# A change to a kernel

A Trainium2 kernel in Tile. Each change is traced through the code before it is run; then its result is given, and at the end why.

## The inputs

From the reference program:

~~~python
D_MODEL = 2048
BATCH = 1
SEQ = 512
DEPTH = 1
N_META = 16
BLOCK_Q = 128
SB_HEADS = 8
SB_HEAD_DIM = 128
SB_WIDTH = SB_HEADS * SB_HEAD_DIM
DIFF_HEADS = 8
DIFF_QK_DIM = 64
DIFF_V_DIM = 2 * DIFF_QK_DIM
DIFF_QK_WIDTH = DIFF_HEADS * 2 * DIFF_QK_DIM
DIFF_WIDTH = DIFF_HEADS * DIFF_V_DIM
MIX_WIDTH = SB_WIDTH + DIFF_WIDTH
IN_SIZES = (SB_WIDTH, SB_WIDTH, SB_WIDTH, SB_WIDTH,
            DIFF_QK_WIDTH, DIFF_QK_WIDTH, DIFF_WIDTH, DIFF_WIDTH)
IN_WIDTH = 4 * SB_WIDTH + 2 * DIFF_QK_WIDTH + 2 * DIFF_WIDTH
ROPE_THETA = 500000.0
ROT_DIM = DIFF_QK_DIM // 4
RMS_EPS = 1e-6
SUBLN_EPS = 1e-5
kernel_name = "hybrid_stickbreak_diffattn_layer"
_drawn_inputs = setup_inputs
def setup_inputs(seed: int = 0) -> dict:
    key = jax.random.key(seed)
    ks = jax.random.split(key, 13)
    f32 = jnp.float32
    x = jax.random.normal(ks[0], (BATCH, SEQ, D_MODEL), f32)
    meta = jax.random.normal(ks[1], (N_META, D_MODEL), f32)
    norm_w = 1.0 + 0.02 * jax.random.normal(ks[2], (DEPTH, D_MODEL), f32)
    w_in = jax.random.normal(ks[3], (DEPTH, D_MODEL, IN_WIDTH), f32) * D_MODEL ** -0.5
    q_norm_w = 1.0 + 0.02 * jax.random.normal(ks[4], (DEPTH, DIFF_QK_DIM), f32)
    k_norm_w = 1.0 + 0.02 * jax.random.normal(ks[5], (DEPTH, DIFF_QK_DIM), f32)
    lambda_q1 = 0.1 * jax.random.normal(ks[6], (DEPTH, DIFF_QK_DIM), f32)
    lambda_k1 = 0.1 * jax.random.normal(ks[7], (DEPTH, DIFF_QK_DIM), f32)
    lambda_q2 = 0.1 * jax.random.normal(ks[8], (DEPTH, DIFF_QK_DIM), f32)
    lambda_k2 = 0.1 * jax.random.normal(ks[9], (DEPTH, DIFF_QK_DIM), f32)
    subln_w = 1.0 + 0.02 * jax.random.normal(ks[10], (DEPTH, DIFF_V_DIM), f32)
    w_out = jax.random.normal(ks[11], (DEPTH, MIX_WIDTH, D_MODEL), f32) * MIX_WIDTH ** -0.5
    return {"x": x, "meta": meta, "norm_w": norm_w, "w_in": w_in,
            "q_norm_w": q_norm_w, "k_norm_w": k_norm_w,
            "lambda_q1": lambda_q1, "lambda_k1": lambda_k1,
            "lambda_q2": lambda_q2, "lambda_k2": lambda_k2,
            "subln_w": subln_w, "w_out": w_out}
def setup_inputs(seed=0):
    import zlib
    import numpy as np
    out = dict(_drawn_inputs(seed))
    spreads = {}
    factors = {'norm_w': 3.761,
     'q_norm_w': 8.0,
     'k_norm_w': 8.0,
     'lambda_q1': 6.971,
     'lambda_k2': 8.0,
     'subln_w': 22.897}
    for name, (base, spread) in spreads.items():
        noise = np.random.default_rng([zlib.crc32(name.encode()), seed]).standard_normal(out[name].shape)
        drawn = base * np.exp(spread * noise) if base else spread * noise
        out[name] = __import__('jax').numpy.asarray(drawn.astype(out[name].dtype))
    for name, factor in factors.items():
        out[name] = (out[name] * factor).astype(out[name].dtype)
    return out
~~~

## The kernel

This version passes the check below. Parts that the changes do not touch are left out, as marked.

~~~python
import math
from contextlib import ExitStack
import numpy as np
import concourse.bacc as bacc
import concourse.bass as bass
import concourse.tile as tile
from concourse import mybir
from concourse.bass_utils import run_bass_kernel_spmd
F32 = mybir.dt.float32
F32R = mybir.dt.float32r
BF16 = mybir.dt.bfloat16
AF = mybir.ActivationFunctionType
ALU = mybir.AluOpType
AX = mybir.AxisListType
P = 128
META = 16
SEQ = 512
T = META + SEQ
QH = SEQ // 2
MH = META // 2
TH = QH + MH
KT = 16
NH = 8
NB = SEQ // P
NKB = 5
H = KT // 2
HO = H - 1
PACE = 0.218
NP = KT - 2 * HO
EPS = 1e-6
# ... lines 31 to 40 left out
M_NW, M_QW, M_KW, M_SW, M_LAM = 0, 16, 17, 18, 19
M_N = 19 + 256
SHUF = [(j + 8) if j < 8 else (j - 8) if j < 16 else j for j in range(32)]
B11, B21, B22, T1, T3, T4, T2 = range(7)
# ... lines 45 to 59 left out
def build(nc, tc, ctx, hT, win, wout, wpl, xT, prm, cst, out):
    V, S, G, PE = nc.vector, nc.scalar, nc.gpsimd, nc.tensor
    hp = tc.high_priority
    cp = ctx.enter_context(tc.tile_pool(name="cp", bufs=1))
    up = ctx.enter_context(tc.tile_pool(name="up", bufs=1))
    wp = ctx.enter_context(tc.tile_pool(name="wp", bufs=1))
    ap_ = ctx.enter_context(tc.tile_pool(name="ap", bufs=1))
    ww = ctx.enter_context(tc.tile_pool(name="ww", bufs=1))
    sp = ctx.enter_context(tc.tile_pool(name="sp", bufs=1))
    pp = ctx.enter_context(tc.tile_pool(name="pp", bufs=2, space=bass.MemoryType.PSUM))
    dp = ctx.enter_context(tc.tile_pool(name="dp", bufs=1, space=bass.MemoryType.DRAM))
    def ps_at(name):
        return pp.tile([P, 1024], F32, tag="at", name=name)
    def ps_pj(name):
        return pp.tile([P, 512], F32, tag="pj", name=name, bufs=4)
    def st_tile(name):
        return ww.tile([P, T], F32, tag="st", name=name, bufs=5)
    def w1_tile(name, dt=F32):
        return ww.tile([P, T], dt, tag="w1", name=name, bufs=2)
    def w3_tile(name, dt=F32):
        return ww.tile([P, T], dt, tag="w3", name=name, bufs=1)
    def sh_tile(name):
        return ww.tile([P, T], F32, tag="sh", name=name)
    half = lambda t: t.rearrange("p (c n) -> p c n", c=2)
    def place(t, c, q):
        return [(t[:, META + c * QH:META + (c + 1) * QH], slice(0, QH))] + (
            [] if q else [(t[:, c * MH:(c + 1) * MH], slice(QH, TH))])
    half_ps = lambda t: t.rearrange("p (c n) -> p c n", c=2)[:, :, :TH]
    def split(hi, lo, src, E=V):
        S.activation(hi, src, AF.Copy)
        E.tensor_tensor(lo, src, hi.bitcast(F32), op=ALU.subtract)
# ... lines 91 to 93 left out
    plan = pairs() + out_pairs()
    last_in = len(pairs()) - 1
    raw = {}
    wops = {}
    QUADS = ("a11", "a21", "a22", "a12")
    LOADS = ("a21","a22","a11","a12")
    def depth(s):
        return H if s <= last_in else HO
    def units(s):
        return slice(0, 4), slice(4, depth(s))
    def w_load(s, which):
        o = s - last_in - 1
        if s == 0:
            t = wp.tile([P, H, P], F32, tag="wr", name=f"wr{s}{which}", bufs=4)
        elif which == "pl":
            t = (cos_t, sin_t)[s % 2][:, :2 * NP * P].rearrange("p (k n) -> p k n", n=P)
            nc.sync.dma_start(t, wpl[o])
        else:
            t = wp.tile([P, H, P], F32, tag="wr", name=f"wr{s}{which}", bufs=4)[:, :depth(s)]
# ... lines 113 to 119 stand in the diff
        n = src.shape[1]
        if spare:
            hi, lo = (pool.tile([P, 4, P], F32R, tag=tag, name=nm + tag)[:, :n] for pool, tag in spare)
        else:
            hi = wp.tile([P, 4, P], F32R, tag="wh", name=nm + "_h", bufs=4)[:, :n]
            lo = wp.tile([P, 4, P], F32R, tag="wl", name=nm + "_l", bufs=4)[:, :n]
        split(hi, lo, src)
        return hi, lo
    SUMS = {"s1": ("a21", "a21", "a22", ALU.add), "s2": ("a11", "a21", "a11", ALU.subtract),
            "s3": ("a21", "a22", "a11", ALU.subtract), "s4": ("a12", "a12", "a11", ALU.subtract)}
    def w_sum(s, which, u):
# ... lines 131 to 150 stand in the diff
                for _, which, _ in STEPS1:
# ... lines 152 to 158 stand in the diff
                if which != "pl" or s > last_in:
                    w_prep(s, which)
                    yield
    ahead = preps()
    ut = [tuple(up.tile([P, 7, TH], F32R, name=f"ut{x}{k}") for x in "hl") for k in range(H)]
    us = [tuple(t.rearrange("p a n -> p (a n)")[:, k * T:(k + 1) * T] for t in ut[HO]) for k in range(NP)]
    def combine(k, x, y, n, E, L=V):
        hl = [t[:, :, :n] for t in ut[k]]
        xs, ys = half(x), half(y)
        E.tensor_tensor(xs[:, 0], xs[:, 1], xs[:, 0], op=ALU.subtract)
        E.tensor_tensor(xs[:, 1], ys[:, 1], xs[:, 1], op=ALU.subtract)
        split(*(t[:, T1:T3 + 1] for t in hl), xs)
# ... lines 171 to 181 stand in the diff
        PE.matmul(o, w[1], u[0], start=False, stop=stop, skip_group_check=more)
    ROWS = ((("a11", "a21"), slice(B11, T2 + 1, T2)), (("a12", "a22"), slice(B21, B22 + 1)))
    def direct(s, k, row, banks, start, stop):
        quads, where = ROWS[row]
        for e, which in enumerate(quads):
            v, *w = wops[s, which][k // 4]
            for c in range(2):
                o = banks[e][c]
                mm(o, [x[:, k - v.start] for x in w], [x[:, where][:, c, :o.shape[1]] for x in ut[k]], start, stop)
    nw = lambda k: pr[:, M_NW + k:M_NW + k + 1]
    ones_in = cp.tile([P, P], F32, name="ident")
    V.memset(ones_in, 1.0 / 2048.0)
    cos_t = cp.tile([P, T], F32, name="cos_t")
    sin_t = cp.tile([P, T], F32, name="sin_t")
    rstd = cp.tile([P, T], F32, name="rstd")
    ps = ps_at("ps_ms")
    msv = half_ps(ps)
    hts = []
    for pool, tag, n in ((ww, "st", 5), (ww, "w1", 2), (ww, "w3", 1), (ww, "sh", 1), (sp, "vh", 1), (sp, "vl", 1)):
        hts += [pool.tile([P, T], F32, tag=tag, name=f"h_{tag}{j}", bufs=n) for j in range(n)]
    for pool, tag in ((sp, "sdk"), (ap_, "a")):
        t = pool.tile([P, 3, T], F32, tag=tag, name="h_" + tag)
        hts += [t[:, j] for j in range(3)]
    order_h = [k + j for k in range(H) for j in (0, H)]
    ht = dict(zip(order_h, hts))
    for which in QUADS:
        w_load(0, which)
# ... lines 209 to 223 stand in the diff
    spare = {"a11": ((sp, "dq0"), (sp, "dq1")), "a21": ((ap_, "ath0"), (ap_, "atl0"))}
    for j, k in enumerate(order_h):
        row, k_ = divmod(k, H)
# ... lines 227 to 233 stand in the diff
        V.scalar_tensor_tensor(lo, half(x), nw(k), hi.bitcast(F32), op0=ALU.mult, op1=ALU.subtract)
        direct(0, k_, row, pj0, j == 0, j == KT - 1)
        g = j % 2
# ... lines 237 to 256 stand in the diff
    nc.sync.dma_start(cols, cst[:, C_COL:C_COL + 8])
    nc.sync.dma_start(cos_t, cst[:, C_COS:C_COS + T])
    nc.sync.dma_start(sin_t, cst[:, C_SIN:C_SIN + T])
    blk64, e0, one128 = cols[:, 0:2], cols[:, 2:3], cols[:, 4:6]
    stage = st_tile("stage")[:, :512]
    nc.sync.dma_start(stage, cst[:, P:640])
    idb = cp.tile([P, P], BF16, name="idb")
    V.tensor_copy(idb, ident)
    msb = cp.tile([P, P], BF16, name="msb")
    V.tensor_copy(msb, stage[:, C_MSB - P:C_MSB])
    mdf = cp.tile([P, P], BF16, name="mdf")
    V.tensor_copy(mdf, stage[:, C_MDF - P:C_MDF])
    ones = cp.tile([P, 8], F32, name="ones")
    one = [ones[:, j:j + 1] for j in range(4)].pop
    ones_t = one()
    V.memset(ones_t, 1.0)
    mhalf = cp.tile([P, 2 * NKB], F32, name="mhalf")
# ... lines 274 to 288 stand in the diff
    rq2 = cp.tile([P, 4], F32, name="rq2")
    rk = cp.tile([P, NKB], F32, name="rk")
    rk2 = cp.tile([P, NKB], F32, name="rk2")
    V.memset(rk, 1.0)
    ps = ps_at("ps_rq")
    for i in range(NB):
        PE.matmul(ps[:, i:i + 1], rstd[:, META + P * i:META + P * (i + 1)], e0, start=True, stop=True)
    for i in range(NKB):
        m = min(P, T - P * i)
        PE.matmul(ps[:m, 4 + i:5 + i], rstd[:, P * i:P * i + m], e0, start=True, stop=True)
    V.tensor_copy(rq, ps[:, 0:4])
    V.tensor_copy(rk[:, 0:4], ps[:, 4:8])
    V.tensor_copy(rk[:META, 4:5], ps[:META, 8:9])
    V.tensor_scalar(rqs, rq, SB_SCALE, None, op0=ALU.mult)
    V.tensor_scalar(nrqs, rq, -SB_SCALE, None, op0=ALU.mult)
    V.tensor_tensor(rq2, rq, rq, op=ALU.mult)
    V.tensor_tensor(rk2, rk, rk, op=ALU.mult)
    nlam = one()
    lt = st_tile("lt")
# ... lines 308 to 312 left out
    V.tensor_tensor(lt, lv[:, :, 0, :], lv[:, :, 1, :], op=ALU.mult)
    V.tensor_reduce(ld, lt, axis=AX.X, op=ALU.add)
    S.activation(le, ld, AF.Exp)
    V.tensor_tensor(nlam, le[:, 1:2], le[:, 0:1], op=ALU.subtract)
    V.tensor_scalar(nlam, nlam, -LAM_INIT, None, op0=ALU.add)
    qw8 = one()
    V.tensor_scalar(qw8, pr[:, M_QW:M_QW + 1], DF_SCALE, None, op0=ALU.mult)
    kw = pr[:, M_KW:M_KW + 1]
    sw8 = one()
    V.tensor_scalar(sw8, pr[:, M_SW:M_SW + 1], 1.0 - LAM_INIT, None, op0=ALU.mult)
    def product(o, ws, b, start=True, stop=True, more=False):
        depth = ws[-1][0].stop
        m = o.shape[1]
        for v, *w in ws:
            for k in range(v.start, v.stop):
                mm(o, [x[:, k - v.start] for x in w], [x[:, b, :m] for x in ut[k]],
                   start and k == 0, stop and k == depth - 1, more)
                yield
    def plain(o, e, c, ws, more):
        m = o.shape[1]
        for k in range(NP):
# ... lines 334 to 340 stand in the diff
            if x not in banks:
                banks[x] = ps_pj(f"pj{s}{x}")[:, :n]
            return banks[x]
        def copied(x):
            t = wp.tile([P, TH], F32, tag="ev", name=f"ev{s}_{x}", bufs=4)[:, :n]
            with hp(offset=600):
                S.activation(t, bank(x), AF.Copy)
            return t
        def add(x, y):
            with hp(offset=600):
                G.tensor_tensor(x, x, y, op=ALU.add)
        def final(x, e, c, y):
            if (s, "pl") in wops:
                yield from plain(bank(x), e, c, wops[s, "pl"], x == "g")
            if base:
                y = base(e, c)
            with hp(offset=600):
                for d, sl in dst(e, c):
                    V.tensor_tensor(d, bank(x)[:, sl], y[:, sl], op=ALU.add)
        if s != last_in:
            w_loads(s + 1)
        m1 = m5 = m7 = u2 = None
        for x, which, b in STEPS if s > 1 else STEPS1:
            more = which == "s2"
            yield from product(bank(x), wops[s, which], b, not more, x in "agd" or s <= last_in, more)
# ... lines 366 to 372 stand in the diff
            elif which == "s3":
# ... lines 374 to 397 stand in the diff
    a_all = ap_.tile([P, 1152 + T], F32, tag="a", name="a_all")
    G.memset(a_all, 0.0)
    a_t = [a_all[:, at_off[i]:at_off[i] + min(P * (i + 2), T)] for i in range(NB)]
    def v_tiles(raw_v, nm):
        G.tensor_tensor(raw_v, raw_v, rstd, op=ALU.mult)
        pt = ps_at(nm + "_pt")
        for b in range(NKB):
            m = min(P, T - b * P)
            PE.transpose(pt[:m, b * P:(b + 1) * P], raw_v[:, b * P:b * P + m], ident)
        vh = sp.tile([P, NKB, P], F32R, tag="vh", name=nm + "_vh")
        vl = sp.tile([P, NKB, P], F32R, tag="vl", name=nm + "_vl")
        pv = pt[:, :NKB * P].rearrange("p (b n) -> p b n", b=NKB)
        split(vh[:, :4], vl[:, :4], pv[:, :4])
        split(vh[:META, 4], vl[:META, 4], pv[:META, 4])
        return vh, vl
    def gate(g, nm, w_tile):
        gf = g[:, META:]
        G.tensor_tensor(gf, gf, rstd[:, META:], op=ALU.mult)
        sg = w_tile(nm + "_sg")[:, :SEQ]
        S.activation(sg, gf, AF.Sigmoid)
        G.tensor_tensor(gf, gf, sg, op=ALU.mult)
        return gf
    def s_views(ps, i):
        n = META + P * (i + 1)
        if n <= 512:
            return n, ps[:, :n], [(ps[:, :max(n, 256)], slice(0, max(n, 256)))], ps[:, n - P:n]
        v = half_ps(ps)
        return n, v, [(v[:, c], slice(c * TH, (c + 1) * TH)) for c in range(2)], v[:, 1, TH - P:]
    def sview(t, i):
        return t if i < 3 else half(t)
    def pv_product(vh, vl, nm, res, gate, tail, last=False):
        starts = [0, 112, 240, 256, 256]
        ops = []
        if last:
            at = [ps_at(f"{nm}_at{j}") for j in range(2)]
        def turned(b):
            i0 = max(b - 1, 0)
            if last:
                pt = (at[0][:, :SEQ], at[1][:, :SEQ], at[1][:, SEQ:])[b % 3]
            else:
                pt = ps_at(f"{nm}_at{b}")[:, :SEQ]
            kk = P if b < 4 else META
            for i in range(i0, NB):
                PE.transpose(pt[:kk, i * P:(i + 1) * P], a_t[i][:, b * P:b * P + kk], ident)
            q0 = starts[b]
            h, l = (ap_.tile([P, SEQ - starts[b % 2]], F32R, tag=f"at{x}{b % 2}",
                             name=f"{nm}_a{x}{b}")[:kk, :SEQ - q0] for x in "hl")
            d = max(i0 * P, q0)
            split(h[:, d - q0:], l[:, d - q0:], pt[:kk, d:])
            if d > q0:
                for t in (h, l):
                    G.memset(t[:, :d - q0].bitcast(F32), 0.0)
            ops.append((b, kk, h, l))
        turned(0)
        yield 1.3
        turned(1)
        yield 2
        po = at[0][:, SEQ:] if last else ps_pj(nm + "_o")
        for n in range(NKB):
            b, kk, h, l = ops[n]
            qs = slice(starts[b], SEQ)
            for n_, (x, y) in enumerate(((vh, h), (vh, l), (vl, h))):
                PE.matmul(po[:, qs], x[:kk, b], y[:kk], start=(b == 0 and n_ == 0),
                          stop=(b == NKB - 1 and n_ == 2))
            if n + 2 < NKB:
                turned(n + 2)
            if n + 2 == NKB - 1 and tail:
                projected.append("a")
            if n == 1 and not tail:
                gs = gate()
            yield 1.1
        while tail and "u" not in projected:
            yield 0.3
        res += [po, gate() if tail else gs]
    mixed_d = [dp.tile([P, SEQ], F32, tag=f"mix{e}", name=f"mixd{e}") for e in range(16)]
    order = mix_order()
# ... lines 474 to 481 left out
        nm = f"sb{hd}"
        yield 0.5
        G.tensor_tensor(rk_, rk_, rstd, op=ALU.mult)
# ... lines 485 to 487 left out
    def sb_head(hd, kst, rv, rq_, rg):
        nm = f"sb{hd}"
        sk = kst[0]
        kh, kl = sk[:, 0], sk[:, 1]
        qh, ql = (sp.tile([P, SEQ], F32R, tag=f"dq{j}", name=f"{nm}_q{j}") for j in range(2))
        split(qh, ql, rq_[:, META:])
        yield 2
        for i in range(NB):
            n, view, spans, diag = s_views(ps_at(f"{nm}_s{i}"), i)
            qs = slice(i * P, (i + 1) * P)
            for j, (o, cs) in enumerate(spans):
                PE.matmul(o, qh[:, qs], kh[:, cs], start=True, stop=False)
                if j == len(spans) - 1:
                    PE.matmul(diag, idb, msb, start=False, stop=False)
                PE.matmul(o, qh[:, qs], kl[:, cs], start=False, stop=False)
                PE.matmul(o, ql[:, qs], kh[:, cs], start=False, stop=True)
            keep = w1_tile(f"{nm}_k{i}")[:, :n]
            beta = w3_tile(f"{nm}_b{i}")[:, :n]
            S.activation(sview(keep, i), view, AF.Sigmoid, scale=nrqs[:, i:i + 1])
            S.activation(sview(beta, i), view, AF.Sigmoid, scale=rqs[:, i:i + 1])
            run = sh_tile(f"{nm}_r{i}")[:, :n]
            V.tensor_tensor_scan(run[:, ::-1], keep[:, ::-1], ones_t.to_broadcast([P, n]), 1.0,
                                 op0=ALU.mult, op1=ALU.mult)
            V.tensor_tensor(a_t[i][:, :n - 1], beta[:, :n - 1], run[:, 1:], op=ALU.mult)
            V.memset(a_t[i][:, n - 1:n], 0.0)
            yield 1.5 if i < 3 else 2.5
        vh, vl = v_tiles(rv, nm)
        yield 1
        res = []
        last = hd == NH - 1
        yield from pv_product(vh, vl, nm, res, lambda: gate(rg[0], nm, w1_tile), hd == NH - 1, last)
        po, gs = res
        V.tensor_tensor(gs, po, gs, op=ALU.mult)
        mixed(hd, gs)
# ... lines 522 to 533 stand in the diff
    def rows_rsqrt(ms, nb, scale, scale2, eps, nm):
        bc = [P, nb, 2]
        m, r = small(nb, nm + "_m"), small(nb, nm + "_r")
        if scale2 is None:
            V.tensor_scalar(m, ms, eps, None, op0=ALU.add)
        else:
            V.tensor_tensor(m, ms, scale2.unsqueeze(2).to_broadcast(bc), op=ALU.mult)
            V.tensor_scalar(m, m, eps, None, op0=ALU.add)
        G.tensor_tensor(r, m, mhalf[:, :2 * nb].rearrange("p (a c) -> p a c", c=2), op=ALU.pow)
        if scale is not None:
            V.tensor_tensor(r, r, scale.unsqueeze(2).to_broadcast(bc), op=ALU.mult)
        return r
    def diff_q(hd, q, qst):
        nm = f"df{hd}"
        qf = q[:, META:]
        qsq = w1_tile(nm + "_qsq")[:, :SEQ]
        S.activation(qsq, qf, AF.Square)
        S.activation(qf, qf, AF.Copy, scale=qw8)
        yield 1.5
        pm = ps_at(nm + "_qm")
# ... lines 554 to 560 stand in the diff
            S.activation(t[h], qf[h], AF.Copy)
            V.tensor_tensor(t[halves[1 - c]], qf[h], t[h].bitcast(F32), op=ALU.subtract)
            qst.append(t)
        qst.append(r)
        yield 4
    def diff_k(hd, k, kst):
        nm = f"df{hd}"
        ksq = w1_tile(nm + "_ksq")
        S.activation(ksq, k, AF.Square)
        S.activation(k, k, AF.Copy, scale=kw)
        yield 1.5
        pm = ps_at(nm + "_km")
        for b in range(NKB):
            m = min(P, T - b * P)
            PE.matmul(pm[:m, 2 * b:2 * b + 2], ksq[:, b * P:b * P + m], blk64, start=True, stop=True)
        mk = small(NKB, nm + "_mk")
        G.memset(mk, 1.0)
        V.tensor_copy(mk[:, :4], pm[:, 0:8].rearrange("p (a c) -> p a c", c=2))
        V.tensor_copy(mk[:META, 4], pm[:META, 8:10])
        r = rows_rsqrt(mk, NKB, rk, rk2, EPS, nm + "_k")
        rd = dp.tile([2, T], F32, tag="rd", name=nm + "_rd", bufs=2)
        for c in range(2):
            nc.sync.dma_start(rd[c:c + 1, :4 * P].rearrange("o (b p) -> p (o b)", p=P), r[:, :4, c])
            nc.sync.dma_start(rd[c:c + 1, 4 * P:].rearrange("o p -> p o"), r[:META, 4:5, c])
# ... lines 585 to 591 stand in the diff
        for c in range(2):
            th, h = dk[:, c], halves[c]
            S.activation(th[h], k[h], AF.Copy)
            V.tensor_tensor(tl[h], k[h], th[h].bitcast(F32), op=ALU.subtract)
            V.tensor_copy(th[halves[1 - c]], th[h].bitcast(F32))
        kst.append(dk)
        yield 1
    def diff_head(hd, kst, rv, rq_, rg):
        nm = f"df{hd}"
        qst = []
        yield from diff_q(hd, rq_, qst)
        rqn = qst.pop()
        dk = kst[0]
        for i in range(NB):
            qs = slice(i * P, (i + 1) * P)
            pts = []
            sums = sp.tile([P, 2], F32, tag="sums", name=f"{nm}_sum{i}", bufs=2)
            for c in range(2):
                n, view, spans, diag = s_views(ps_at(f"{nm}_s{i}{c}"), i)
                for j, (o, cs) in enumerate(spans):
                    PE.matmul(o, qst[c][:, qs], dk[:, c, cs], start=True, stop=False)
                    if j == len(spans) - 1:
                        PE.matmul(diag, idb, mdf, start=False, stop=False)
                    PE.matmul(o, qst[c][halves[c], qs], dk[halves[c], 2, cs], start=False, stop=True)
                mxn = sp.tile([P, 1], F32, tag="mxn", name=f"{nm}_mx{i}{c}", bufs=4)
                V.tensor_reduce(mxn, view, axis=AX.XY if i == 3 else AX.X, op=ALU.max, negate=True)
                V.tensor_tensor(mxn, mxn, rqn[:, i, c:c + 1], op=ALU.mult)
                pt = (w1_tile, w3_tile)[c](f"{nm}_p{i}{c}")[:, :n]
                S.activation(sview(pt, i), view, AF.Exp, bias=mxn, scale=rqn[:, i, c:c + 1],
                             accum_out=sums[:, c:c + 1])
                pts.append(pt)
            rec = sp.tile([P, 2], F32, tag="rec", name=f"{nm}_rec{i}", bufs=2)
            V.reciprocal(rec, sums)
            cf = sp.tile([P, 1], F32, tag="cf", name=f"{nm}_cf{i}", bufs=2)
            V.tensor_tensor(cf, rec[:, 1:2], nlam, op=ALU.mult)
            V.tensor_scalar(pts[0], pts[0], rec[:, 0:1], None, op0=ALU.mult)
            V.scalar_tensor_tensor(a_t[i][:, :n], pts[1], cf, pts[0], op0=ALU.mult, op1=ALU.add)
            yield (2.2, 3.3, 2.5, 4.5)[i]
        vh, vl = v_tiles(rv, nm)
        yield 1
        res = []
        yield from pv_product(vh, vl, nm, res, lambda: gate(rg[0], nm, w3_tile), hd == NH - 1)
        po, gs = res
        osq = w1_tile(nm + "_osq")[:, :SEQ]
        S.activation(osq, po, AF.Square)
        V.tensor_tensor(gs, po, gs, op=ALU.mult)
        yield 2
        pm = ps_at(nm + "_om")
        for i in range(NB):
            PE.matmul(pm[:, 2 * i:2 * i + 2], osq[:, i * P:(i + 1) * P], one128, start=True, stop=True)
        r = rows_rsqrt(pm[:, 0:8].rearrange("p (a c) -> p a c", c=2), NB, None, None, SUB_EPS, nm + "_o")
        rd = dp.tile([1, SEQ], F32, tag="ro", name=nm + "_ro", bufs=2)
        nc.sync.dma_start(rd.rearrange("o (b p) -> p (o b)", p=P), r[:, :, 0])
        bc = w3_tile(nm + "_bo")[:, :SEQ]
        nc.sync.dma_start(bc, rd.to_broadcast([P, SEQ]))
        V.scalar_tensor_tensor(gs, gs, sw8, bc, op0=ALU.mult, op1=ALU.mult)
        mixed(8 + hd, gs)
# ... lines 649 to 674 stand in the diff
            for e in range(2):
                for c in range(2):
                    for d, sl in place(res[e], c, False):
                        with hp(offset=600):
                            S.activation(d, pj0[e][c][:, sl], AF.Copy)
        else:
            for _ in proj_pair(s, lambda e, c: place(res[e], c, False)):
                step(pace)
        early.start((diff_k if plan[s][0] == "d_kv" else sb_keys)(plan[s][1], res[0], kst))
        return res[1]
    def q_pair(s, *paces):
        res = [st_tile(f"o{s}{x}") for x in "ab"]
        for _ in proj_pair(s, lambda e, c: place(res[e], c, True)):
            step(early, *paces)
        early.drain()
        return res
    for s in range(0, last_in + 1, 4):
        hd = plan[s][1]
        kst = []
        v = kv_pair(s, kst)
        q, g = q_pair(s + 1, pace)
        if hd < NH - 1:
            pace.start(diff_head(hd, kst, v, q, [g]))
            kst = []
# ... lines 699 to 704 stand in the diff
            q, kst = g, []
            v = kv_pair(s + 2, kst)
            class Tail(Pace):
                def tick(self, n):
# ... lines 709 to 750 stand in the diff
def constants():
    c = np.zeros((P, C_N), np.float32)
    r = np.arange(P)
    c[:, C_ID:C_ID + P] = np.eye(P)
    c[:, C_MSB:C_MSB + P] = np.where(r[None, :] >= r[:, None], NEG, 0.0)
    c[:, C_MDF:C_MDF + P] = np.where(r[None, :] > r[:, None], NEG, 0.0)
    c[:, C_BLK:C_BLK + P] = np.where(r[None, :] // 64 == r[:, None] // 64, 1.0 / 64.0, 0.0)
    c[:, C_ONE:C_ONE + P] = 1.0 / 128.0
    inv = (np.float32(500000.0) ** (-np.arange(0, 16, 2, dtype=np.float32) / np.float32(16))).astype(np.float32)
    ang = np.arange(T, dtype=np.float32)[None, :] * inv[:, None]
    cos, sin = np.cos(ang).astype(np.float32), np.sin(ang).astype(np.float32)
    c[:, C_COS:C_COS + T] = 1.0
    for b in (0, 64):
        c[b:b + 8, C_COS:C_COS + T] = cos
        c[b + 8:b + 16, C_COS:C_COS + T] = cos
        c[b:b + 8, C_SIN:C_SIN + T] = -sin
        c[b + 8:b + 16, C_SIN:C_SIN + T] = sin
# ... lines 768 to 778 left out
def kernel(x, meta, norm_w, w_in, q_norm_w, k_norm_w, lambda_q1, lambda_k1,
# ... lines 780 to 782 left out
    rows = [x[0, :QH], meta[:MH], x[0, QH:], meta[MH:]]
# ... lines 784 to 789 left out
    wp = np.stack([o4[2 * HO:, :, es, :].transpose(1, 2, 0, 3).reshape(P, 2 * NP, P) for es in oes])
    xT = np.ascontiguousarray(x[0].T.reshape(16, P, SEQ))
# ... lines 792 to 809 left out
~~~

## The check

Each version is built for the chip and then run in the instruction-level simulator with its race detector on. The run must end, and the outputs must be finite and agree with the reference within bounds. A version can fail by a data race, a semaphore race, a deadlock, NaN or inf, wrong values, a read of memory that it has not written, or a refusal by the build. The simulator fills memory that was never written with NaN and refuses most reads of bytes that still belong to an earlier tile. Tile gives a tile its slot at its first write; tiles of one tag take their slots in the order in which the code first writes them, while other ready work may be reordered; a deadlock over slots is found when the kernel is built.

## Change 1, to the kernel above

~~~diff
--- before.py
+++ after.py
@@ -113,7 +113,7 @@
             nc.sync.dma_start(t, (win[s] if o < 0 else wout[o])[QUADS.index(which)])
         raw[s, which] = t
     def w_loads(s):
-        order = QUADS if s in (1, last_in + 1) else LOADS
+        order = QUADS if s in (1, last_in + 2) else LOADS
         for which in () if s == len(plan) else order if s <= last_in else (*order, "pl"):
             w_load(s, which)
     def w_split(src, nm, spare=None):
@@ -131,20 +131,37 @@
         if which in SUMS:
             o, x, y, op = SUMS[which]
             with hp(offset=600):
-                G.tensor_tensor(raw[s, o][:, u], raw[s, x][:, u], raw[s, y][:, u], op=op)
-    def w_prep(s, which, u=None, summed=False, spare=None):
-        for v in units(s) if u is None else (units(s)[u],):
+                (V if (s, which) in () else G).tensor_tensor(raw[s, o][:, u], raw[s, x][:, u], raw[s, y][:, u], op=op)
+    def w_halves(s, u, *which):
+        v = units(s)[u]
+        n = v.stop - v.start
+        if s == 0:
+            ts = [raw[0, x][:, v] for x in which]
+        else:
+            t = wp.tile([P, 2, 4, P], F32, tag="wr", name=f"wr{s}{which[0]}{u}", bufs=4)
+            ts = [t[:, j, :n] for j in range(2)]
+        for t, x in zip(ts, which):
+            nc.sync.dma_start(t, (win[s] if s == 0 else wout[0])[QUADS.index(x)][:, v])
+            raw[s, x, u] = t
+    def w_half(s, which, u, spare=None):
+        with hp(offset=600):
+            v = units(s)[u]
+            wops.setdefault((s, which), []).append((v, *w_split(raw[s, which, u], f"w{s}{which}{v.start}", spare)))
+    def w_prep(s, which, summed=False):
+        for v in units(s):
             if which == "pl":
                 v = slice(0, 2 * NP)
             elif not summed:
                 w_sum(s, which, v)
             src = raw[s, SUMS[which][0] if which in SUMS else which]
             with hp(offset=600):
-                wops.setdefault((s, which), []).append((v, *w_split(src[:, v], f"w{s}{which}{v.start}", spare)))
+                wops.setdefault((s, which), []).append((v, *w_split(src[:, v], f"w{s}{which}{v.start}")))
             if which == "pl":
                 break
     def preps():
         for s in range(1, len(plan)):
+            if s == last_in + 1:
+                continue
             while (s, "a12") not in raw:
                 yield
             if s == 1:
@@ -152,7 +169,7 @@
                     if which == "s3":
                         for v in units(1):
                             w_sum(1, "s2", v)
-                    w_prep(s, which, None, which == "s2")
+                    w_prep(s, which, which == "s2")
                     yield
                 continue
             for which in ("a11", "s1", "s2", "s3", "a12", "pl", "a22", "s4"):
@@ -171,11 +188,6 @@
         E.tensor_tensor(ys[:, 1], ys[:, 1], xs[:, 0], op=ALU.subtract)
         E.tensor_tensor(ys[:, 0], ys[:, 0], ys[:, 1], op=ALU.subtract)
         split(*(t[:, T4:T2 + 1] for t in hl), ys, L)
-    def operands(k, x, y, n, E, L=V):
-        hl = [t[:, :, :n] for t in ut[k]]
-        split(*(t[:, B11] for t in hl), half(x)[:, 0])
-        split(*(t[:, B21:B22 + 1] for t in hl), half(y))
-        combine(k, x, y, n, E, L)
     def mm(o, w, u, start, stop, more=False):
         PE.matmul(o, w[0], u[0], start=start, stop=False, skip_group_check=more)
         PE.matmul(o, w[0], u[1], start=False, stop=False, skip_group_check=more)
@@ -209,15 +221,12 @@
     def h_loads(*ks):
         for k in ks:
             nc.sync.dma_start(ht[k], hT[k])
-    def w_halves(u, *which):
-        for x in which:
-            nc.sync.dma_start(raw[0, x][:, units(0)[u]], win[0, QUADS.index(x)][:, units(0)[u]])
     h_loads(0)
-    w_halves(0, "a11", "a21")
+    w_halves(0, 0, "a11", "a21")
     h_loads(H)
-    w_halves(0, "a12", "a22")
+    w_halves(0, 0, "a12", "a22")
     h_loads(*order_h[2:6])
-    w_halves(1, "a11", "a21", "a12", "a22")
+    w_halves(0, 1, "a11", "a21", "a12", "a22")
     h_loads(*order_h[6:])
     w_loads(1)
     pj0 = [[ps_pj(f"pj0{e}{c}")[:, :TH] for c in range(2)] for e in range(2)]
@@ -227,7 +236,7 @@
         quads, where = ROWS[row]
         if k_ in (0, 4):
             for which in quads:
-                w_prep(0, which, k_ // 4, False, spare.get(which) if k_ else None)
+                w_half(0, which, k_ // 4, spare.get(which) if k_ else None)
         hi, lo = (t[:, where] for t in ut[k_])
         x = ht[k]
         S.activation(hi, half(x), AF.Copy, scale=nw(k))
@@ -237,20 +246,24 @@
         if g == 0:
             acc = (cos_t, rstd)[j // 2 % 2]
         t = sin_t if g else acc
-        S.activation(t, x, AF.Square)
-        if g:
-            G.tensor_tensor(acc, acc, t, op=ALU.add)
-        if g == 2 - 1:
-            for c in range(2):
-                PE.matmul(msv[:, c], ones_in, acc[:, c * TH:(c + 1) * TH], start=(j == g), stop=(j == KT - 1))
-        V.tensor_scalar(x, x, nw(k), None, op0=ALU.mult)
+        with hp(offset=1):
+            S.activation(t, x, AF.Square)
+            if g:
+                (G, G, G, G, G, G, G, G)[j // 2].tensor_tensor(acc, acc, t, op=ALU.add)
+            if g == 2 - 1:
+                for c in range(2):
+                    PE.matmul(msv[:, c], ones_in, acc[:, c * TH:(c + 1) * TH], start=(j == g), stop=(j == KT - 1))
+        if j in (11,12,13,14,15):
+            S.activation(x, x, AF.Copy, scale=nw(k))
+        else:
+            V.tensor_scalar(x, x, nw(k), None, op0=ALU.mult)
         if j >= 4 and row:
             k_ -= 4 // 2
-            combine(k_, ht[k_], ht[k_ + H], TH, (V, G, G, G, G, G, G, G)[k_], (V, V, V, V, V, V, V, V)[k_])
+            combine(k_, ht[k_], ht[k_ + H], TH, (G, G, G, G, V, V, V, V)[k_], (V, V, V, V, V, V, V, V)[k_])
     for _ in range(3):
         next(ahead)
     for k_ in range(H - 4 // 2, H):
-        combine(k_, ht[k_], ht[k_ + H], TH, (V, G, G, G, G, G, G, G)[k_], (V, V, V, V, V, V, V, V)[k_])
+        combine(k_, ht[k_], ht[k_ + H], TH, (G, G, G, G, V, V, V, V)[k_], (V, V, V, V, V, V, V, V)[k_])
     ident = ones_in
     nc.sync.dma_start(ident, cst[:, C_ID:C_ID + P])
     cols = cp.tile([P, 8], F32, name="cols")
@@ -274,15 +287,16 @@
     V.memset(mhalf, -0.5)
     t = w1_tile("rin_t")
     ms = w3_tile("rin_ms")
-    for c in range(2):
-        for dst, sl in place(ms, c, False):
-            V.tensor_scalar(dst, msv[:, c, sl], EPS, None, op0=ALU.add)
-    S.activation(t, ms, AF.Ln)
-    S.activation(rstd, t, AF.Exp, scale=-0.5)
-    G.tensor_tensor(t, rstd, rstd, op=ALU.mult)
-    V.tensor_tensor(t, ms, t, op=ALU.mult)
-    V.tensor_scalar(t, t, -0.5, 1.5, op0=ALU.mult, op1=ALU.add)
-    V.tensor_tensor(rstd, rstd, t, op=ALU.mult)
+    with hp(offset=1):
+        for c in range(2):
+            for dst, sl in place(ms, c, False):
+                V.tensor_scalar(dst, msv[:, c, sl], EPS, None, op0=ALU.add)
+        S.activation(t, ms, AF.Ln)
+        S.activation(rstd, t, AF.Exp, scale=-0.5)
+        G.tensor_tensor(t, rstd, rstd, op=ALU.mult)
+        V.tensor_tensor(t, ms, t, op=ALU.mult)
+        V.tensor_scalar(t, t, -0.5, 1.5, op0=ALU.mult, op1=ALU.add)
+        V.tensor_tensor(rstd, rstd, t, op=ALU.mult)
     rq = cp.tile([P, 4], F32, name="rq")
     rqs = cp.tile([P, 4], F32, name="rqs")
     nrqs = cp.tile([P, 4], F32, name="nrqs")
@@ -334,7 +348,7 @@
             mm(o, [x[:, e * NP + k] for x in ws[0][1:]], [x[:, c * TH:c * TH + m] for x in us[k]],
                False, more or k == NP - 1, more)
             yield
-    def proj_pair(s, dst, base=None, wait=None):
+    def proj_pair(s, dst, base=None):
         n = TH if plan[s][0].endswith("kv") else QH
         banks = {}
         def bank(x):
@@ -366,7 +380,7 @@
             next(ahead, None)
             if which == "a11":
                 m1 = copied(x)
-                if base and not wait:
+                if base:
                     add(base(0, 0), m1)
             elif which == "s1":
                 m5 = copied(x)
@@ -374,24 +388,18 @@
                 m7 = copied(x)
                 if u2 is not None:
                     add(m7, u2)
-                if base and not wait:
+                if base:
                     add(base(1, 0), m7)
             elif which == "s2":
                 u2 = copied(x)
                 add(m5, u2)
                 if s == 1:
                     add(m7, u2)
-                if base and not wait:
+                if base:
                     add(base(0, 1), m5)
                     add(base(1, 1), m5)
-            elif wait is None:
+            else:
                 yield from final(x, *{"b": (0, 0, m1), "e": (0, 1, m5), "c": (1, 0, m7)}[x])
-        if wait:
-            yield from wait()
-            for e, c, m in ((0, 0, m1), (1, 0, m7), (0, 1, m5), (1, 1, m5)):
-                add(base(e, c), m)
-            for x, e, c, y in (("b", 0, 0, m1), ("e", 0, 1, m5), ("c", 1, 0, m7)):
-                yield from final(x, e, c, y)
         yield from final("g", 1, 1, m5)
         next(ahead, None)
     at_off = [0, 256, 640, 1152]
@@ -522,12 +530,12 @@
         yield 1
     lo_half, hi_half = slice(0, 64), slice(64, 128)
     halves = (lo_half, hi_half)
-    def rope(x, ts, nm):
+    def rope(x, ts, nm, A=G, B=G):
         n = ts.stop - ts.start
         sh = sh_tile(nm + "_sh")[:, :n]
         V.stream_shuffle(sh, x, SHUF)
-        G.tensor_tensor(sh, sh, sin_t[:, ts], op=ALU.mult)
-        G.tensor_tensor(x, x, cos_t[:, ts], op=ALU.mult)
+        A.tensor_tensor(sh, sh, sin_t[:, ts], op=ALU.mult)
+        B.tensor_tensor(x, x, cos_t[:, ts], op=ALU.mult)
         V.tensor_tensor(x, x, sh, op=ALU.add)
     def small(nb, nm):
         return sp.tile([P, nb, 2], F32, tag="sm", name=nm, bufs=4)
@@ -554,7 +562,7 @@
         for i in range(NB):
             PE.matmul(pm[:, 2 * i:2 * i + 2], qsq[:, i * P:(i + 1) * P], blk64, start=True, stop=True)
         r = rows_rsqrt(pm[:, 0:8].rearrange("p (a c) -> p a c", c=2), NB, rq, rq2, EPS, nm + "_q")
-        rope(qf, slice(META, T), nm + "_q")
+        rope(qf, slice(META, T), nm + "_q", *((G, G) if hd == 0 else (G, G)))
         for c in range(2):
             t = sp.tile([P, SEQ], F32R, tag=f"dq{c}", name=f"{nm}_qs{c}")
             h = halves[c]
@@ -585,7 +593,7 @@
         bc = w3_tile(nm + "_bc")
         for c in range(2):
             nc.sync.dma_start(bc[halves[c]], rd[c:c + 1, :].to_broadcast([64, T]))
-        rope(k, slice(0, T), nm + "_k")
+        rope(k, slice(0, T), nm + "_k", *((G, G) if hd == 0 else (G, G)))
         V.tensor_tensor(k, k, bc, op=ALU.mult)
         dk = sp.tile([P, 3, T], F32R, tag="sdk", name=nm + "_dk")
         tl = dk[:, 2]
@@ -649,26 +657,31 @@
         yield 1
     class Pace:
         def __init__(self):
-            self.gen, self.left = None, 0.0
+            self.gens, self.left = [], 0.0
         def start(self, gen):
-            self.drain()
-            self.gen, self.left = gen, 0.0
+            if not self.gens:
+                self.left = 0.0
+            self.gens.append(gen)
+            while len(self.gens) > 1:
+                self.left = 0
+                self.tick(0)
         def tick(self, n=1.0):
             self.left -= n
-            while self.gen is not None and self.left <= 0:
-                x = next(self.gen, None)
+            while self.gens and self.left <= 0:
+                x = next(self.gens[0], None)
                 if x is None:
-                    self.gen = None
+                    self.gens.pop(0)
                 else:
                     self.left += x
         def drain(self):
-            while self.gen is not None:
+            while self.gens:
                 self.left = 0
                 self.tick(0)
     pace, early = Pace(), Pace()
+    rate = [1.0]
     def step(*paces):
         for p in paces:
-            p.tick(PACE)
+            p.tick(PACE * rate[0])
     def kv_pair(s, kst):
         res = [st_tile(f"o{s}{x}") for x in "ab"]
         if s == 0:
@@ -699,6 +712,7 @@
             v = kv_pair(s + 2, kst)
             q, g = q_pair(s + 3, pace)
             pace.start(sb_head(hd, kst, v, q, [g]))
+            rate[0] = 1.0
         else:
             gates = [], []
             pace.start(diff_head(hd, kst, v, q, gates[0]))
@@ -709,42 +723,79 @@
                     if "a" in projected:
                         Pace.tick(self, n)
             tail = Tail()
-            tail.gen = sb_head(hd, kst, v, q, gates[1])
+            tail.start(sb_head(hd, kst, v, q, gates[1]))
             for x, t in zip(gates, q_pair(s + 3, pace, tail)):
                 x.append(t)
             projected.append("u")
             pace.drain()
             pace = tail
+    def spread(k, row, x):
+        where = ROWS[row][1]
+        split(*(t[:, where, :QH] for t in ut[k]), half(x))
     def staging(k):
-        if k == 4:
+        kind = "cwwscws"[k]
+        if kind == "c":
             return cos_t[:, :SEQ], sin_t[:, :SEQ]
-        if k == 6:
+        if kind == "s":
             return [st_tile(f"mr{k}{x}")[:, :SEQ] for x in "ab"]
         t = wp.tile([P, 2, SEQ], F32, tag="wr", name=f"mr{k}", bufs=4)
         return t[:, 0], t[:, 1]
+    s = last_in + 1
+    banks = [[ps_pj(f"pj{s}{e}{c}")[:, :QH] for c in range(2)] for e in range(2)]
     pace.tick(0)
+    held = {}
+    def stage(k):
+        held[k] = staging(k)
+        for j in range(2):
+            nc.sync.dma_start(held[k][j], mixed_d[order[k + j * HO]])
+    w_halves(s, 0, "a11", "a21")
+    stage(0)
+    w_halves(s, 0, "a12", "a22")
+    for k in range(1, 4):
+        stage(k)
+    w_halves(s, 1, "a11", "a21")
+    w_halves(s, 1, "a12", "a22")
     for k in range(HO):
-        pace.tick(0)
-        t = staging(k)
-        for j in range(2):
-            nc.sync.dma_start(t[j], mixed_d[order[k + j * HO]])
-        operands(k, *t, QH, (V, G, V, G, G, G, G)[k], (V, V, V, V, V, G, V)[k])
-    w_loads(last_in + 1)
+        for row in range(2):
+            pace.tick(0)
+            if k in (0, 4):
+                for which in ROWS[row][0]:
+                    w_half(s, which, k // 4)
+            spread(k, row, held[k][row])
+            direct(s, k, row, banks, k + row == 0, False)
+            pace.tick(2)
+        for j in (k - 1,) if k < HO - 1 else range(k - 1, HO):
+            if j >= 0:
+                combine(j, *held[j], QH, (V, G, V, G, V, G, G)[j], (V, V, V, V, V, V, V)[j])
+                if j + 4 < HO:
+                    stage(j + 4)
+    w_load(s, "pl")
+    w_loads(s + 1)
     for _ in range(3):
         next(ahead)
-    def last_head():
-        while pace.gen is not None:
-            yield
-    for s in range(last_in + 1, len(plan)):
+    pace.drain()
+    w_prep(s, "pl")
+    rows = plan[s][2:]
+    xr = [st_tile(f"xr{s}_{e}")[:, :SEQ] for e in range(2)]
+    for t, r in zip(xr, rows):
+        nc.sync.dma_start(t, xT[r])
+    for e in range(2):
+        for c in range(2):
+            x = half(xr[e])[:, c]
+            for _ in plain(banks[e][c], e, c, wops[s, "pl"], False):
+                pass
+            with hp(offset=600):
+                V.tensor_tensor(x, banks[e][c], x, op=ALU.add)
+        nc.sync.dma_start(out[rows[e] * P:(rows[e] + 1) * P], xr[e])
+    for s in range(last_in + 2, len(plan)):
         last = s == len(plan) - 1
         rows = plan[s][2:]
         xr = [st_tile(f"xr{s}_{e}")[:, :SEQ] for e in range(2)]
         for t, r in zip(xr, rows):
             nc.sync.dma_start(t, xT[r])
         part = lambda e, c: half(xr[e])[:, c]
-        for _ in proj_pair(s, lambda e, c: [(part(e, c), slice(0, QH))], part,
-                           last_head if s == last_in + 1 else None):
-            pace.tick(0.5)
+        for _ in proj_pair(s, lambda e, c: [(part(e, c), slice(0, QH))], part):
+            pass
         for t, r in zip(xr, rows):
             for c in range(2) if last else (slice(0, 2),):
                 nc.sync.dma_start(half(out[r * P:(r + 1) * P])[:, c], half(t)[:, c])
~~~

### Trace

1. The hunks in order.
- `w_loads`: the `QUADS` order moves from `last_in + 1` to `last_in + 2`.
- `w_halves`/`w_half`: half loads of a pair's quadrants, using tag `wr` (4 slots) for s > 0, then splits into `wh`/`wl` (4 slots each).
- `w_prep` loses `u` and `spare`; `preps` skips `last_in + 1`.
- `operands` is removed.
- The first loop gets the new half loads, `hp(offset=1)`, `S.activation` scaling for j of 11 to 15, and other `combine` engines.
- The rstd block gets `hp(offset=1)`.
- `proj_pair` loses `wait`; `rope` gets engine arguments.
- `Pace` holds a list `gens`; `rate` is added.
- The tail now takes four `pj` banks, `direct` products, staging in cos_t/sin_t, `wr` and `st`, and a separate plain part for `last_in + 1`.

2. First pair. `w_load(0, which)` makes the four raw tiles. `w_halves(0, 0, "a11", "a21")` stores `raw[0, x][:, v]` as `raw[0, x, 0]` and loads the same region of `win[0]` as before. The u=1 call does slice 4:8. `w_half(0, which, k_ // 4, ...)` at k_=0 reads u=0 and at k_=4 reads u=1, appending to `wops` in the order that `direct` indexes with `k // 4`. All names exist before they are read.

3. First-loop engines. `S.activation(x, x, AF.Copy, scale=nw(k))` multiplies by a [P,1] operand; ACTIVATE computes func(scale*in+bias), so it equals the `V.tensor_scalar`. `combine` with E of G or V touches SBUF tiles only, so no PSUM operand bars GpSimd. `hp` alters priority, and the dependencies on `acc`, `x` and `msv` are still tracked through the tiles. `rope` still resolves to G and G.

4. Does `Pace.start` run a generator too soon? With one old generator, `tick(0)` pops it and, since left is 0, continues into the new one up to its first yield. For `sb_head` this reads `kst[0]`; `q_pair` ends with `early.drain()`, so the keys are already there. For `diff_head` `rg[0]` is read only inside `gate()`, late. `tail.start(...)` finds an empty list and advances nothing. `Tail.tick(self, n)` always receives an argument. This part holds.

5. Tail, PSUM. `banks` makes four `ps_pj` tiles, [P,512] F32 each, one bank each, and tag `pj` has `bufs=4`. The diff head of hd 7 was drained before `pace = tail`, and the last `sb_head` uses `at[0][:, SEQ:]` for `po`, so it needs no `pj` slot. The four banks are first written by `direct` at k=0 and stay live until the `V.tensor_tensor(x, banks[e][c], x, ...)` after `plain`.

6. Tail, `wr`. HO=7, and `units(s)` is slice(0,4) and slice(4,7). First writes go: halves u0 (2 tiles), `mr1`, `mr2`, halves u1 (2), `mr5`, then four quadrants of `last_in + 2`. Each tile is 4096 bytes per partition, as the tag had. The fifth needs the first one's splits at k=0, which depend on no later `wr` tile. `mr5` is staged after `combine(1)`. No cycle arises here. Staging in cos_t/sin_t at k=0 is renewed by `stage(4)` after `combine(0)`, and the "pl" load follows `combine(4)`, so write-after-read order is tracked on the same tile.

7. `spread`/`direct` values. Row 0 writes slots 0 and 6 (`B11`, `T2`) and row 1 slots 1 and 2; `combine` later rewrites slot 6 after `direct` read it. `start` is true for k=0, row 0 only, which for every bank is its first matmul (e and c loops inside). The last `plain` gives stop. The definition of `mixed` is left out, so which heads land in `us` is not checked.

8. Tail, `wh`/`wl`: does the order of first writes fit four slots? By k=4 each k-half uses four `wh`: a11, a21, a12, a22. The u1 set takes over after `direct` k=3 and is released after `direct` k=6. Next the code runs `w_load(s, "pl")`, `w_loads(s + 1)` and three `next(ahead)`. The pairs up to `last_in` have used all their preps, so the generator stands in `while (s, "a12") not in raw` at `last_in + 2` (or at the yield before it). That name now exists. The three calls therefore perform `w_prep` for a11, s1 and s2 of `last_in + 2`, with two units each: six `wh` tiles and six `wl` tiles. Only afterwards does `w_prep(s, "pl")` write the seventh, for `last_in + 1`.

9. Run the slots. a11u0, a11u1, s1u0 and s1u1 fill the four. s2u0 must wait until a11u0 is released. Its last readers are the matmuls of `product(bank(x), wops[s, which], ...)` in `proj_pair(last_in + 2)`. That product's output is a new `ps_pj` tile, a fifth one of tag `pj`. All four `pj` slots are held by `banks` of `last_in + 1`, per step 5.

10. What frees a `pj` slot? Each bank is read by the add after `plain(banks[e][c], e, c, wops[s, "pl"], False)`, and every one of the four `plain` calls reads the "pl" `wh`/`wl` tile. Tiles of one tag are first written in code order, so "pl" cannot take a slot before s2u0 and s2u1.
The chain is: pl waits for s2, s2 for a11's product, that product for a `pj` bank, and the bank for pl. It closes on itself.

11. Could something break it? `hp(offset=600)` surrounds the splits of both s2 and pl, and priority does not reorder first writes of a tag. `spare` is not passed, so neither goes to another pool. The former code had pl inside `preps` in step with its own pair, and its `pj` banks were not all held by a waiting pair while the next pair's preps were queued. No printed line gives another slot.

12. Weighing. The printed lines up to the tail hold in data and order. The cycle over `wh`/`wl` and `pj` depends on slot counts and code order, not on timing, so it should be met on every schedule, when the kernel is built. Forecast: a deadlock over slots.

Verdict before the run: it deadlocks (chance of passing: 6 in 100).

### Result

The version deadlocked.

~~~text
DeadlockException: Deadlock detected!
Tile pj33a_12404 (needed by I-12405, InstMatmult from kernel.py::192) is waiting for a slot of tag 'pj' of pool 'pp' (bufs=4); all of that tag's slots are held by pj3200_11862, pj3201_11863, pj3210_11864, pj3211_11865.
Tile wr34a21_12395 (needed by I-12396, InstDMACopy from kernel.py::113) is waiting for a slot of tag 'wr' of pool 'wp' (bufs=4); all of that tag's slots are held by wr33a11_12316, wr33a12_12322, wr33a21_12318, wr33a22_12320.
Tile w33s20_h_12344 (needed by I-12346, InstActivation from kernel.py::89) is waiting for a slot of tag 'wh' of pool 'wp' (bufs=4); all of that tag's slots are held by w33a110_h_12325, w33a114_h_12329, w33s10_h_12334, w33s14_h_12339.
Tile xr34_1_12670 (needed by I-12672, InstDMACopy from kernel.py::795) is waiting for a slot of tag 'st' of pool 'ww' (bufs=5); all of that tag's slots are held by xr32_0_12357, xr32_1_12358, xr33_0_12391, xr33_1_12392, xr34_0_12669.
If the tiles on a line above must be live at the same time, raise bufs= for their tag or give some of them another tag.
  line 857, in kernel: with tile.TileContext(nc, schedule_with_timeline_sim=True) as tc, ExitStack() as ctx:
~~~

## Trying a fix

Steps 8 to 10 found it: `w33s20_h` waits for `wh`, held by `w33a11` and `w33s1` splits; `pj33a` waits for the four `pj32` banks, whose plain products need the later pair-32 "pl" split. That split must precede the three `next(ahead)`.

~~~diff
--- before.py
+++ after.py
@@ -771,9 +771,9 @@
                     stage(j + 4)
     w_load(s, "pl")
+    w_prep(s, "pl")
     w_loads(s + 1)
     for _ in range(3):
         next(ahead)
     pace.drain()
-    w_prep(s, "pl")
     rows = plan[s][2:]
     xr = [st_tile(f"xr{s}_{e}")[:, :SEQ] for e in range(2)]
~~~

The "pl" split now needs only slots freed by `direct` of k=4 to 6. Pair 33 gets three slots at first, and `w33s14` waits for the plain products, which need no later weight tile. The banks then free `pj`, and `st` and `wr` follow. The last head uses neither `wh` nor `pj` in the printed lines. The left-out `mixed`, or a wrong value hidden by the deadlock, remains a modest risk. Chance of passing: 88 in 100.

The patched version passed the check.

The pass shows that the new order of first writes closes no cycle over slots; the patched version was not run on a chip. The patch cures the fault and keeps the change. It gives up one slot each of `wh` and `wl` for pair 33's early splits until the plain products end. The cause's "must precede the three `next(ahead)`" is too strong: by the slot count, preceding `w33s14`, the fourth of pair 33's splits, would do, for example after the first `next(ahead)`. A place just before the s2 split would not do, because the two units each of a11 and s1 already fill the four slots, and none of them is released before a product of pair 33 gets a `pj` bank. The forecast's risk over `mixed` was a guess at left-out lines.

## Why change 1 failed

Rule, from the statement of the check: tiles of one tag are first written in code order, so a tile whose readers must run before the other tiles of its tag can be released may not stand behind as many of those tiles as the tag has slots. Before the change `preps` wrote pl before a22 and s4 of its own pair, and so ahead of all the next pair's splits; `if s == last_in + 1: continue` removed that, and the call by hand, `w_prep(s, "pl")`, stood after the three `next(ahead)`.

On a chip. The build stops while the instructions are being ordered, so no program exists and nothing reaches a chip.

The trace in hindsight. The forecast was right. Steps 8 to 10 decided it. One side claim, in step 11, is not borne out: "its `pj` banks were not all held by a waiting pair while the next pair's preps were queued". With `wait`, the old code ran `final` for b, e, c and g only after `wait()`, so four `pj` banks stayed open there. `STEPS` is left out, but `next(ahead, None)` ran after each of its steps, with three calls before; with seven steps or more the generator would go past pair 32's eight preps into pair 33's. What the printed lines do show is pl's earlier place in `preps`. Step 8's position of the generator rested on left-out lines too; the message settles it. The patched version passed with the four banks still open across `pace.drain()`, so restoring pl's place in the order was enough.

To carry over. When a preparation leaves a shared in-order generator and is called by hand, count the first writes of its tag that now precede it, and check whether their release needs a resource held by the work that waits for it.
